# A change to a kernel

A Trainium2 kernel in Tile. Each change is traced through the code before it is run; then its result is given, and at the end why.

## The inputs

From the reference program:

~~~python
D_MODEL = 1024
BATCH = 1
SEQ = 256
DEPTH = 2
N_MIXERS = 2
NORM_EPS = 1e-6
D_RNN = 128 * round(4 * D_MODEL / (3 * 128))
LRU_BLOCKS = 16
LRU_BLOCK = D_RNN // LRU_BLOCKS
LRU_C = 8.0
CONV_WIDTH = 4
FOX_HEADS = 16
FOX_HEAD_DIM = D_MODEL // FOX_HEADS
QUERY_BLOCK = 128
PEER_HEADS = 8
PEER_KEYS = 128
PEER_EXPERTS = PEER_KEYS * PEER_KEYS
PEER_TOPK = 16
PEER_QDIM = 256
PEER_HALF = PEER_QDIM // 2
TOKEN_CHUNK = 128
DEPTH_2 = 1
D_MIX = 512
N_BRANCH = 3
GLA_HEADS = 4
GLA_DK = 64
GLA_DV = 128
GLA_RANK = 16
GLA_TAU = 16.0
GLA_CHUNK = 64
POOL_WINDOWS = (2, 4, 8, 16)
POOL_GROUPS = 4
POOL_GC = D_MIX // POOL_GROUPS
MOBA_HEADS = 8
MOBA_DH = D_MIX // MOBA_HEADS
MOBA_BLOCK = 256
MOBA_TOPK = 3
MOBA_QBLOCK = 128
D_FF = -(-8 * D_MODEL // (3 * 256)) * 256
EPS = 1e-6
NEG = -1e30
IN_SIZES = (GLA_HEADS * GLA_DK, GLA_HEADS * GLA_DK, GLA_HEADS * GLA_DV, GLA_RANK,
            GLA_HEADS * GLA_DV, D_MIX, D_MIX, D_MIX, D_MIX, N_BRANCH * D_MODEL)
def setup_inputs(seed=0):
    out = dict(first_inputs(seed))
    for name, value in second_inputs(seed + 1).items():
        if name != "x":
            out[name + "_2"] = value
    return out
def setup_inputs(seed=0):
    import zlib
    import numpy as np
    out = dict(_drawn_inputs(seed))
    spreads = {}
    factors = {'l0_lru_ra_b': 8.0,
     'l0_lru_ri_b': 7.943,
     'l0_ffn_mod_b': 3.263,
     'l1_mix_norm_g': 6.741,
     'l1_mix_mod_b': 5.074,
     'l1_fox_q_norm_g': 8.0,
     'l1_fox_k_norm_g': 8.0,
     'l1_ffn_norm_g': 2.993,
     'l1_ffn_mod_b': 3.679,
     'gla_b_g_2': 2.9}
    for name, (base, spread) in spreads.items():
        noise = np.random.default_rng([zlib.crc32(name.encode()), seed]).standard_normal(out[name].shape)
        drawn = base * np.exp(spread * noise) if base else spread * noise
        out[name] = __import__('jax').numpy.asarray(drawn.astype(out[name].dtype))
    for name, factor in factors.items():
        out[name] = (out[name] * factor).astype(out[name].dtype)
    return out
~~~

## The kernel

This version passes the check below. Parts that the changes do not touch are left out, as marked.

~~~python
from contextlib import ExitStack, nullcontext
import numpy as np
import concourse.bass as bass
import concourse.tile as tile
from concourse import mybir
F32 = mybir.dt.float32
F32R = mybir.dt.float32r
BF = mybir.dt.bfloat16
U32 = mybir.dt.uint32
AF = mybir.ActivationFunctionType
ALU = mybir.AluOpType
AX = mybir.AxisListType
P = 128
T = 256
D = 1024
NCH = 8
RT = 11
EPS = 1e-6
SLOW = 1.1
SCRATCH = 62
WAIT = 4
LAGS = 1
# ... lines 23 to 29 stand in the diff
MULS = "papadapa"
# ... lines 31 to 37 stand in the diff
NEG = -1e30
def gate_pairs():
    out = []
    for j in range(RT):
        lo, hi = (j * P) // 88 * 88, -(-((j + 1) * P) // 88) * 88
        out.append(list(range(lo // P, min(RT, -(-hi // P)))))
    return out
PAIRS = gate_pairs()
NG = 2 * sum(len(p) for p in PAIRS)
NGU = -(-NG // 8)
RANKS, CAND = [], 0
for _a0, _a1, _nb in ((0, 1, 16), (1, 2, 8), (2, 4, 5), (4, 8, 3), (8, 16, 1)):
    RANKS.append((_a0, _a1, _nb, CAND))
# ... lines 51 to 57 left out
VEC = Layout()
for _l, _n in ((0, "mix"), (0, "ffn"), (1, "mix"), (1, "ffn")):
    VEC.add(f"l{_l}_{_n}_norm_g", 8)
    VEC.add(f"l{_l}_{_n}_mod_b", 24)
for _k in range(4):
    VEC.add(f"conv_w{_k}", RT)
# ... lines 64 to 74 left out
def host_arrays(inp):
# ... lines 76 to 78 left out
    def tiles(w, n=P):
        k, m = w.shape
        return np.ascontiguousarray(
            w.reshape(k // P, P, m // n, n).transpose(2, 1, 0, 3).reshape(m // n, P, k // P * n))
# ... lines 83 to 93 left out
    vec = np.zeros((P, VEC.n), np.float32)
# ... lines 95 to 118 left out
    a["lru_in"] = tiles(f["l0_lru_in_w"][:, 2 * D:])
# ... lines 120 to 166 left out
class Eng:
# ... lines 168 to 171 left out
    def __getattr__(self, op):
        f = getattr(self.eng, op)
        def call(*args, **kw):
# ... lines 175 to 184 left out
            else:
                src = max([out] + [x for x in list(args[1:]) + list(kw.values()) if hasattr(x, "shape")],
                          key=lambda t: int(np.prod(t.shape[1:])))
# ... lines 188 to 211 left out
        self.sync = Eng(clock, "SP", nc.sync, 0, 0)
class Stream:
    RAW, SPL = 3, 4
# ... lines 215 to 224 stand in the diff
        while self.loaded <= self.split_:
            self._load()
        self.raw[self.split_], r = None, self.raw[self.split_]
        hi = self.pool.tile([P, 1024], F32R, name="whi", bufs=self.SPL)
        lo = self.pool.tile([P, 1024], F32R, name="wlo", bufs=self.SPL)
        if self.k.soonest(ACT=947, DVE=HI_DVE) == "ACT":
            self.nc.scalar.copy(hi, r)
        else:
            self.nc.vector.tensor_copy(hi, r)
        self.parts[self.split_] = (hi, lo)
        self.split_ += 1
        return lambda eng: eng.tensor_sub(lo, r, hi.bitcast(F32))
    def ahead(self, limit):
        n = min(len(self.units), limit)
        while self.split_ < min(n, self.used + self.SPL):
            lo = self._split()
            lo(self.k.lo_engine or self.k.either(1024))
            while self.loaded < min(n, self.split_ + self.RAW):
                self._load()
    def begin(self):
        los = []
        while self.split_ < min(len(self.units), self.used + self.SPL):
            los.append(self._split())
        return los
    def get(self, ahead=True, limit=None):
        if ahead:
            self.ahead(limit or len(self.units))
        p = self.parts.pop(self.used)
        self.used += 1
        return p
class Kern:
    def __init__(self, tc, a):
        self.tc, self.a = tc, a
        self.clock = Clock()
        self.nc = NC(tc.nc, self.clock)
        self.lo_engine = None
        self.mod_n = 0
        self.slots = []
    def either(self, n):
        nc, c = self.nc, self.clock
        return nc.gpsimd if c.at("POOL") + nc.gpsimd.cost(n) < c.at("DVE") + nc.vector.cost(n) else nc.vector
    def soonest(self, **cost):
        return min(cost, key=lambda e: self.clock.at(e) + cost[e])
    def copier(self, n):
        nc, c = self.nc, self.clock
        return nc.scalar.copy if c.at("ACT") + nc.scalar.cost(n) < c.at("DVE") + nc.vector.cost(n) \
            else nc.vector.tensor_copy
    def pump(self, gen, ahead=0.0):
        t = self.clock
        while max(t.at(e) for e in ("DVE", "ACT", "POOL", "DMA")) <= t.t["PE"] + ahead:
            r = next(gen, self)
            if r is self:
                return False
            if r == "wait":
                break
        return True
    def mm3(self, out, wh, wl, rh, rl, first, last):
        mm = self.nc.tensor.matmul
        mm(out, wh, rh, start=first, stop=False, skip_group_check=True)
        mm(out, wh, rl, start=False, stop=False, skip_group_check=True)
        return mm(out, wl, rh, start=False, stop=last, skip_group_check=True)
    def ps(self):
        return self.psum.tile([P, 512], F32, name="ps", bufs=4)
    def ps2(self):
        return self.psum.tile([P, 1024], F32, name="ps2", bufs=2)
    def vec(self, name, j=None, n=1):
        o, w = VEC.at[name]
        if j is None:
            return self.vecs[:, o:o + w]
        return self.vecs[:, o + j:o + j + n]
    def row_tile(self, name, bufs):
        if self.slots:
            self.slots.append(self.slots.pop(0))
            return self.slots[-1]
        return self.work.tile([P, T], F32, name=name, bufs=bufs)
    def sq_chunk(self, x, n, scale=1.0):
        nc, s = self.nc, self.sums[n % 2]
        if n < 2:
            return nc.scalar.activation(s, x, AF.Square, scale=scale)
        t = self.row_tile("sq", 2)
        i = nc.scalar.activation(t, x, AF.Square, scale=scale)
        nc.gpsimd.tensor_add(s, s, t)
        return i
    def before_norm(self, x, gs, n, c):
        nc, g = self.nc, gs[:, c:c + 1]
        nc.scalar.activation(self.hh[:, c], x[:, c], AF.Copy, scale=g)
        nc.vector.scalar_tensor_tensor(self.hl[:, c], x[:, c], g, self.hh[:, c].bitcast(F32),
                                       op0=ALU.mult, op1=ALU.subtract)
        self.last_sq = self.sq_chunk(x[:, c], n)
# ... lines 314 to 322 stand in the diff
        for t in range(2):
# ... lines 324 to 330 stand in the diff
            n = T + 2
            two = shift[:, 0:NCH, None].to_broadcast([P, NCH, 2])
            nc.scalar.copy(hx[:, :, T:], two)
            nc.vector.tensor_sub(lx[:, :, T:], two, hx[:, :, T:].bitcast(F32))
# ... lines 335 to 341 stand in the diff
            for k, c in enumerate(self.BANKS):
                s = slice(c * P, (c + 1) * P)
                for i in g:
                    with tc.issue_after(b.ins) if b is not None else nullcontext():
                        mm = self.mm3(outs[i][:, 0:n], *(t[:, s] for t in w[i]), hx[:, c, 0:n], lx[:, c, 0:n],
                                      k == 0, k == NCH - 1)
                    step += 1
                    if step == rows_at:
                        with tc.issue_after(mm.ins):
                            self.pow = r1 = self.rstd_rows(r[:, 512:])
                        for lo in los[1:2]:
                            with tc.issue_after(r1.ins):
                                lo(nc.gpsimd)
                        for lo in los[2:]:
                            lo(nc.vector)
                    if step == bcast_at:
                        with tc.issue_after(mm.ins):
                            b = self.rstd_bcast(r)
                        nc.scalar.copy(self.rb, r[:, 0:T])
            if g is groups[0]:
                with tc.issue_after(self.last_sq.ins):
                    los = self.ws.begin()
                for lo in los[:1]:
                    lo(nc.vector)
        self.normed = x, gs, shift
        return outs
    def after_early(self, outs, dst, slots):
        nc = self.nc
        x, gs, shift = self.normed
        s = slots[0][:, 0:4]
        def out(i):
            nc.vector.tensor_mul(dst[i], outs[i][:, 0:T], self.rb)
            if shift is not None:
                nc.vector.tensor_copy(s[:, i:i + 1], outs[i][:, T:T + 1])
                nc.scalar.activation(dst[i], dst[i], AF.Identity, bias=s[:, i:i + 1])
        t = slots[1:]
        for c in self.BANKS[1::2]:
            nc.scalar.activation(t[c], x[:, c], AF.Copy, scale=gs[:, c:c + 1])
        out(0)
# ... lines 381 to 391 stand in the diff
    def normed_chunk(self, r, c, xg, shift):
        t = self.row_tile("nt", 3)
        self.nc.vector.tensor_mul(t, xg[:, c], r)
        self.normed_split(t, c, shift)
    def normed_split(self, t, c, shift):
# ... lines 397 to 407 stand in the diff
        nc.scalar.activation(t, c, AF.Tanh, scale=0.5)
        nc.vector.tensor_scalar(t, t, 0.5, 0.5, op0=ALU.mult, op1=ALU.add)
        nc.vector.tensor_mul(c, c, t)
    def mod_col(self, key, bufs, c, j, queue):
        nc = self.nc
        r = bufs[self.mod_n % len(bufs)]
        self.mod_n += 1
        queue.dma_start(r, self.a[f"mod_{key}"][j])
        nc.vector.scalar_tensor_tensor(r, r, 1.0, c, op0=ALU.mult, op1=ALU.mult,
                                       accum_out=self.mods[key][:, j:j + 1])
    def mod_task(self, key, bufs, c, n0, n1, queue):
        nc = self.nc
        res = self.mods[key]
        for j in range(n0, n1):
            self.mod_col(key, bufs, c, j, queue)
            yield
        b0, _ = VEC.at[f"l{key}_mod_b"]
        nc.vector.tensor_add(res[:, n0:n1], res[:, n0:n1], self.vecs[:, b0 + n0:b0 + n1])
        if n0 < 16 <= n1:
            nc.vector.scalar_tensor_tensor(self.gs[key], res[:, 8:16], 1.0, self.vec(f"l{key}_norm_g"),
                                           op0=ALU.add, op1=ALU.mult)
# ... lines 429 to 436 stand in the diff
                self.mm3(o, wh[:, s], wl[:, s], hh[:, c], hl[:, c], c == order[0], c == order[-1])
    BANKS = (0, 2, 4, 6, 1, 3, 7, 5)
    def accumulate(self, acc, n_units, rows, done, limit=None):
        tail = 2
        for i in range(n_units - tail):
            yield i
            wh, wl = self.ws.get(limit=limit and limit(i))
            yh, yl = rows(i)
            for n in self.BANKS:
                s = slice(n * P, (n + 1) * P)
                self.mm3(acc(n), wh[:, s], wl[:, s], yh, yl, i == 0 and n % 2 == 0, False)
        last = range(n_units - tail, n_units)
        w = []
        for i in last:
            yield i
            w.append(self.ws.get(i == last[0], limit and limit(i)))
        y = [rows(i) for i in last]
        for n in self.BANKS:
            s = slice(n * P, (n + 1) * P)
            for i, (wh, wl), (yh, yl) in zip(last, w, y):
                self.mm3(acc(n), wh[:, s], wl[:, s], yh, yl, i == 0 and n % 2 == 0, i == n_units - 1)
            done(n)
    def split(self, hi, lo, src, psum=False):
        self.nc.scalar.copy(hi, src)
        n = int(np.prod(src.shape[1:]))
        (self.nc.vector if psum else self.either(n)).tensor_sub(lo, src, hi.bitcast(F32))
    def setup(self, ctx):
# ... lines 464 to 466 left out
        self.psum = ctx.enter_context(tc.tile_pool(name="psum", bufs=1, space=bass.MemoryType.PSUM))
# ... lines 468 to 470 left out
        nc.scalar.dma_start(self.vecs, a["vec"])
        self.ones = c.tile([P, 2], F32, name="ones")
        nc.vector.memset(self.ones, 1.0)
# ... lines 474 to 499 left out
        self.mods = {k: c.tile([P, 24], F32, name="mod_" + k) for k in ("0_mix", "0_ffn", "1_mix", "1_ffn")}
        self.gs = {k: m[:, 8:16] for k, m in self.mods.items()}
        self.rb = c.tile([P, T], F32, name="rb")
        self.rstd = c.tile([P, 2], F32, name="rstd")
        self.x = c.tile([P, NCH, T], F32, name="x")
        self.hx = c.tile([P, NCH, T + 2], F32R, name="hh")
        self.lx = c.tile([P, NCH, T + 2], F32R, name="hl")
        self.hh, self.hl = self.hx[:, :, 0:T], self.lx[:, :, 0:T]
        self.xdram = self.dram.tile([P, NCH * T], F32, name="xdram")
        self.gdram = self.dram.tile([P, 64, NLOW * 4], F32, name="gdram")
        self.ws = Stream(self, self.wpool, self.all_units())
# ... lines 511 to 513 left out
    def all_units(self):
        a, u = self.a, []
        def tiles(name, i0=None, i1=None):
            ap = a[name]
# ... lines 518 to 526 stand in the diff
                tiles("fox_f")
                tiles("fox_og", 0, 4)
                for nb in FOX_ORDER:
                    tiles("fox_qkv", 4 * nb, 4 * nb + 4)
                tiles("fox_og", 4)
                tiles("fox_out")
            tiles(f"pq_{l}")
            tiles(f"pu_{l}")
            for i in self.v_order():
                u.append(a[f"pv_{l}"][:, i])
        tiles("w_qk")
        tiles("w_g1")
        tiles("w_rest", 8, 16)
        tiles("w_mv")
        tiles("w_gv")
        tiles("w_rest", 4, 8)
        tiles("w_rest", 0, 4)
        tiles("w_rest", 16)
        for i in range(4):
            for n in "abc":
                tiles(f"br_{n}", i, i + 1)
        tiles("w_out")
        for i in range(22):
            u.append(a["ffn_gate"][i])
            u.append(a["ffn_up"][i])
        tiles("ffn_down")
# ... lines 553 to 556 left out
    def lru(self):
        tc, nc, a = self.tc, self.nc, self.a
        R = RT
        with tc.tile_pool(name="lru", bufs=1, side="right", reuse_waits="tile") as p, \
                tc.tile_pool(name="lruw", bufs=1, side="right", reuse_waits="tile") as self.work:
            x, hh, hl = self.x, self.hh, self.hl
            cr = p.tile([P, D], F32, name="c_rows")
            mb = [p.tile([P, D], F32, name=f"mraw{i}") for i in range(3)]
            xT = a["xT"].rearrange("p (c t) -> p c t", c=NCH)
            for c in range(0, NCH, 2):
                nc.sync.dma_start(x[:, c:c + 2], xT[:, c:c + 2])
            tmp = p.tile([P, RT, T], F32, name="xc")
            self.silu_rows(cr, tmp.rearrange("p c t -> p (c t)")[:, 0:D])
            m0 = self.mods["0_mix"]
            bias, ng = self.vec("l0_mix_mod_b"), self.vec("l0_mix_norm_g")
            gs = self.gs["0_mix"]
            self.sums = [self.work.tile([P, T], F32, name=f"sum{i}") for i in range(2)]
            for c in range(NCH):
                self.sq_chunk(x[:, c], c)
            def normed_part(c, rb):
# ... lines 577 to 579 left out
                nc.vector.scalar_tensor_tensor(gs[:, c:c + 1], m0[:, 8 + c:9 + c], 1.0, ng[:, c:c + 1],
                                               op0=ALU.add, op1=ALU.mult)
                nc.scalar.activation(xc[:, c], x[:, c], AF.Copy, scale=gs[:, c:c + 1])
                self.normed_chunk(rb, c, xc, m0)
            def background():
# ... lines 585 to 608 stand in the diff
                    self.proj(ps, hh, hl)
                if j < GB:
                    nc.scalar.activation(gb[:, j], ps, AF.Gelu)
                else:
                    nc.scalar.copy(gb[:, j], ps)
            rb = self.rb
# ... lines 615 to 617 left out
            nc.scalar.copy(rb, ps[:, 0:T])
            wide = [self.ps2() for _ in range(2)]
            acc = [t[:, k:k + 512] for t in wide for k in (0, 512)] + [self.ps() for _ in range(4)]
            def at(n):
                return acc[n // 2][:, n % 2 * T:(n % 2 + 1) * T]
            for c in range(NCH):
                normed_part(c, rb)
                w = [self.ws.get(limit=2 * c + AHEAD if c < NCH - 2 else None) for _ in range(2)]
                for n in range(16) if c < NCH - 1 else (*range(12, 16), *range(12)):
                    wh, wl = w[n // 8]
                    s = slice(n % 8 * P, (n % 8 + 1) * P)
                    self.mm3(at(n), wh[:, s], wl[:, s], hh[:, c], hl[:, c], c == 0 and n % 2 == 0, c == NCH - 1)
                    if c == NCH - 1:
                        if n < R:
                            branch_x(n, at(n))
# ... lines 633 to 641 stand in the diff
            nc.scalar.activation(v[0], v[0], AF.Exp, scale=-1.0)
            nc.vector.tensor_scalar(v[1], v[0], 2.0, None, op0=ALU.add)
            nc.vector.reciprocal(v[1], v[1])
            nc.vector.tensor_mul(v[0], v[0], v[1])
# ... lines 646 to 649 left out
                nc.vector.tensor_scalar(v[2], v[2], 2.0 / k, None, op0=ALU.add)
            nc.vector.tensor_mul(v[2], v[2], v[0])
            nc.vector.tensor_scalar(v[3], lam, -1.0, 0.0, op0=ALU.mult, op1=ALU.max)
            nc.vector.tensor_add(v[3], v[3], v[2])
# ... lines 654 to 685 stand in the diff
                self.either(T).tensor_mul(tt[:, j], tt[:, j], gb[:, j])
                self.split(yh[:, j], yl[:, j], tt[:, j])
            for j in range(R):
                gates(j)
                self.pump(bg)
                if j == SQ:
                    nc.scalar.activation(tt[:, 0:SQ + 1], tt[:, 0:SQ + 1], AF.Sqrt)
            nc.scalar.activation(tt[:, SQ + 1:], tt[:, SQ + 1:], AF.Sqrt)
            for j in range(SQ + 1):
                state(j)
            for j in range(GB, R):
                branch_g(j)
                self.pump(bg)
            if GB < R:
                nc.scalar.activation(gb[:, GB:], gb[:, GB:], AF.Gelu)
            for j in range(SQ + 1, R):
                state(j)
            rows = [ri[:, 0, j] for j in range(10)]
            self.slots, self.sums = rows[2:], rows[:2]
            self.finish(R, lambda i: (yh[:, i], yl[:, i]), m0, self.gs["0_ffn"], bg)
            self.slots = []
            ps = self.early(x, self.gs["0_ffn"], self.mods["0_ffn"])
            for _ in bg:
# ... lines 709 to 711 left out
    def finish(self, n, rows, m, gs, bg=None, step=None):
        nc, x = self.nc, self.x
        acc = [self.ps2() for _ in range(2)]
        def at(c):
            return acc[c // 4][:, (c % 4) * T:(c % 4 + 1) * T]
        def done(c):
            nc.vector.scalar_tensor_tensor(x[:, c], at(c), m[:, 16 + c:17 + c], x[:, c], op0=ALU.mult, op1=ALU.add)
            self.before_norm(x, gs, self.BANKS.index(c), c)
        for i in self.accumulate(at, n, rows, done):
            if step is not None:
                step(i)
            if bg is not None:
                self.pump(bg)
            if i == n - 3:
                for _ in bg or ():
                    pass
    def peer(self, l, ps, gs, shift=None, tasks=None):
        tc, nc, a = self.tc, self.nc, self.a
        key = f"{l}_ffn"
        m = self.mods[key]
        x, hh, hl = self.x, self.hh, self.hl
        xf = x.rearrange("p c t -> p (c t)")
        NL = NLOW
        with tc.tile_pool(name="W", bufs=1, side="right", reuse_waits="tile") as wp:
# ... lines 736 to 780 left out
            def heads(h, t):
# ... lines 782 to 801 left out
                def slots(s):
# ... lines 803 to 845 left out
            def onehots(oh):
# ... lines 847 to 849 left out
                def make(i):
# ... lines 851 to 857 left out
                    for s in range(2):
                        n = 2 * i + s
                        e = {"a": "ACT", "d": "DVE", "p": "POOL"}[MULS[n % len(MULS)]]
                        if e == "ACT":
                            for k in range(2):
                                nc.scalar.activation(gg[:, k, s], B[:, k], AF.Copy,
                                                     scale=tp[:, 2 + s, 2 * i + k:2 * i + k + 1])
                        else:
                            (nc.vector if e == "DVE" else nc.gpsimd).tensor_mul(gg[:, :, s], B, tok(2 + s))
                    waiting.append((i, A, gg))
                def use():
                    i, A, gg = waiting.pop(0)
# ... lines 870 to 899 left out
            with tc.tile_pool(name="oh", bufs=1, side="right", reuse_waits="tile") as oh:
# ... lines 901 to 964 left out
            order = self.v_order()
            with tc.tile_pool(name="vp", bufs=1, side="right", reuse_waits="tile") as vp:
# ... lines 967 to 995 left out
        for _ in range(3):
# ... lines 997 to 1003 left out
        ps = [self.ps(), self.ps()]
# ... lines 1005 to 1042 left out
    def rows_proj(self, out, n):
        wh, wl = self.ws.get()
        for c in range(2):
            for t in range(2):
                k = 2 * n + c
                s = slice(c * 512, (c + 1) * 512)
                q = slice(t * P, (t + 1) * P)
                self.mm3(out[:, t * 512:(t + 1) * 512], self.hh[:, k, q], self.hl[:, k, q], wh[:, s], wl[:, s],
                         k == 0, k == NCH - 1)
    def fox(self, ps):
        tc, nc = self.tc, self.nc
        x, hh, hl = self.x, self.hh, self.hl
        key = "1_mix"
        m = self.mods[key]
        with tc.tile_pool(name="fox", bufs=1, side="right", reuse_waits="tile") as p, \
                tc.tile_pool(name="foxw", bufs=1, side="right", reuse_waits="tile") as self.work:
            qk = p.tile([P, 16, T], F32, name="qk")
            v = p.tile([P, 2, D], F32, name="v")
            og = p.tile([P, NCH, T], F32, name="og")
            pT = p.tile([P, 8, 6, P], F32, name="pT")
            raw = p.tile([P, 2, 2, D], F32, name="raw_qk")
            o = p.tile([P, 2, D], F32, name="o")
            sums = p.tile([P, 2, 16], F32, name="sums")
            rsum = p.tile([P, 2, 16], F32, name="rsum")
            identr = p.tile([P, P], F32R, name="identr")
# ... lines 1068 to 1074 stand in the diff
                for g in (64, 96):
# ... lines 1076 to 1088 stand in the diff
            nc.scalar.activation(w, w, AF.Ln, scale=0.5, bias=self.half)
            nc.vector.scalar_tensor_tensor(z, z, 0.0, w, op0=ALU.min, op1=ALU.add)
            nc.vector.tensor_tensor_scan(cum, self.ones[:, 0:1].to_broadcast([P, T]), z, 0.0, op0=ALU.mult, op1=ALU.add)
            one = self.ones[:, 0:1].to_broadcast([P, T])
            nc.scalar.copy(nck, cum)
            nc.vector.tensor_copy(cq[0:64], one[0:64])
            nc.scalar.copy(cq[64:96], nck[64:96].bitcast(F32))
            nc.vector.tensor_sub(cq[96:], cum[96:], nck[96:].bitcast(F32))
            nc.vector.tensor_sub(nck[32:64], nck[32:64].bitcast(F32), cum[32:64])
            nc.scalar.activation(nck[0:32], nck[0:32].bitcast(F32), AF.Copy, scale=-1.0)
            nc.vector.tensor_copy(nck[64:], one[64:])
# ... lines 1100 to 1102 left out
            oh = p.tile([P, NCH, T], F32R, name="oh")
            ol = p.tile([P, NCH, T], F32R, name="ol")
            def turn(hf):
                hs = slice(8 * hf, 8 * hf + 8)
# ... lines 1107 to 1109 left out
                for g in range(2):
                    for t in range(2):
                        r = raw[:, g, t, 512 * hf:512 * hf + 512].rearrange("p (h e) -> p h e", e=64)
# ... lines 1113 to 1115 left out
                for g in range(2):
                    for c0 in (4 * hf, 4 * hf + 2):
                        ps = self.ps()
                        for c in range(2):
                            for t in range(2):
                                nc.tensor.transpose(ps[:, (2 * c + t) * P:(2 * c + t + 1) * P],
                                                    raw[:, g, t, (c0 + c) * P:(c0 + c + 1) * P], self.ident)
                        nc.scalar.activation(qk[:, 8 * g + c0:8 * g + c0 + 2].rearrange("p c t -> p (c t)"), ps,
                                             AF.Copy, scale=gains[:, g:g + 1])
                        yield
            def bias(h, qb, out, nk):
                c = self.work.tile([P, P], F32R, name="cqh", bufs=4)
                q = slice(qb * P, (qb + 1) * P)
                nc.vector.tensor_scalar(c, cq[:, q].bitcast(F32), sel[:, h:h + 1], None, op0=ALU.mult)
                nc.tensor.matmul(out, c, nck[:, 0:nk], start=False, stop=False, skip_group_check=True)
# ... lines 1131 to 1233 left out
        ps = self.ps()
# ... lines 1235 to 1245 left out
        self.nc.scalar.activation(tmp, ps, AF.Tanh, scale=0.5)
        self.nc.vector.scalar_tensor_tensor(out, tmp, 1.0, ps, op0=ALU.add, op1=ALU.mult)
    def block2(self, ps, out):
        tc, nc, a = self.tc, self.nc, self.a
        x, hh, hl = self.x, self.hh, self.hl
        with tc.tile_pool(name="mixed", bufs=1, side="right", reuse_waits="tile") as mp:
            ps = self.mixers(mp, ps)
        with tc.tile_pool(name="ffn", bufs=1, side="right", reuse_waits="tile") as p, \
                tc.tile_pool(name="ffnw", bufs=1, side="right", reuse_waits="tile") as self.work:
            self.ffn(p, ps, out)
    def mixers(self, mp, ps):
        tc, nc, a = self.tc, self.nc, self.a
        x, hh, hl = self.x, self.hh, self.hl
        p = mp
        with ExitStack() as ctx:
            self.work = ctx.enter_context(tc.tile_pool(name="mixw", bufs=1, side="right", reuse_waits="tile"))
# ... lines 1262 to 1265 left out
            gates = p.tile([P, 24, T], F32, name="gates")
# ... lines 1267 to 1269 left out
            with tc.tile_pool(name="mixin", bufs=1, side="right", reuse_waits="tile") as q:
                self.branches(q, ps, wg2, wpool, gates, ya, yb, yc)
                nc.scalar.dma_start(x.rearrange("p c t -> p (c t)"), self.xdram)
            p2 = ctx.enter_context(tc.tile_pool(name="mixout", bufs=1, side="right", reuse_waits="tile"))
            mh = p2.tile([P, NCH, T], F32R, name="mh")
            ml = p2.tile([P, NCH, T], F32R, name="ml")
            f = p2.tile([P, NCH, T], F32, name="f")
            for u in range(4):
                t = []
                for b, y in enumerate((ya, yb, yc)):
                    wh, wl = self.ws.get()
                    ps = self.ps()
                    for n in range(2):
                        for c in range(4):
                            s = slice(c * T + n * P, c * T + (n + 1) * P)
                            self.mm3(ps[:, n * T:(n + 1) * T], wh[:, s], wl[:, s], y[0][:, c], y[1][:, c],
                                     c == 0, c == 3)
                    g = gates[:, 8 * b + 2 * u:8 * b + 2 * u + 2].rearrange("p c t -> p (c t)")
                    nc.vector.scalar_tensor_tensor(g, g, 1.0, ps, op0=ALU.add, op1=ALU.mult)
                    t.append(g)
                for g in t[1:]:
                    self.either(512).tensor_add(t[0], t[0], g)
                c = slice(2 * u, 2 * u + 2)
                self.split(mh[:, c], ml[:, c], gates[:, c])
            rows = [gates[:, j] for j in range(10)]
            self.slots, self.sums = rows[2:], rows[:2]
# ... lines 1296 to 1307 stand in the diff
                    nc.vector.tensor_mul(f[:, c], f[:, c], ps[:, :T])
                added = self.either(T).tensor_add(x[:, c], f[:, c], x[:, c]) if MIX_ADD else nc.vector.tensor_add(x[:, c], f[:, c], x[:, c])
                self.before_norm(x, self.vec("norm_ffn_pre_2"), n, c)
            self.slots = []
            return self.early(x, self.vec("norm_ffn_pre_2"), how=MIX_HOW)
    def branches(self, p, ps, wg2, wpool, gates, ya, yb, yc):
        nc = self.nc
        hh, hl = self.hh, self.hl
        def tile(name, *shape, dt=F32):
            return p.tile([P, *shape], dt, name=name)
        chains = []
        def step():
            for c in list(chains):
                if next(c, self) is self:
                    chains.remove(c)
        def cols(dst, scale=None, fn=AF.Copy):
            n = dst.shape[1]
            ps = self.ps2()
            for i in range(n):
                self.proj(ps[:, i * T:(i + 1) * T], hh, hl)
                step()
            ps = ps[:, :n * T].rearrange("p (n t) -> p n t", n=n)
            if scale is None:
                nc.scalar.copy(dst, ps)
            else:
                nc.scalar.activation(dst, ps, fn, scale=scale)
        there = set()
# ... lines 1335 to 1341 stand in the diff
            dm = self.work.tile([P, 2 * P], F32, name="sq", bufs=2)
            nc.vector.tensor_scalar(dm, di, 0.0, NEG, op0=ALU.is_gt, op1=ALU.mult)
            nc.vector.tensor_add(dist, di, dm)
            masks = tile("masks", 7, 64)
            bi = self.work.tile([P, T], F32, name="nt", bufs=3)[:, 0:64]
# ... lines 1347 to 1349 left out
                               channel_multiplier=-1, allow_small_or_imprecise_dtypes=True)
                nc.vector.tensor_scalar(masks[:, k], bi, 0.0, 0.125, op0=ALU.is_le, op1=ALU.mult)
                nc.vector.scalar_tensor_tensor(masks[:, k], bi, float(-w), masks[:, k], op0=ALU.is_gt, op1=ALU.mult)
# ... lines 1353 to 1359 stand in the diff
            qd = [tile(f"qd{k}", 2, T) for k in range(2)]
            for t in kd + qd:
                nc.gpsimd.memset(t, 0.0)
# ... lines 1363 to 1365 left out
            sums, rsum = tile("sums", 2, 8), tile("rsum", 2, 8)
            gf = gates.rearrange("p n t -> p (n t)")
# ... lines 1368 to 1372 left out
            pp = gates[:, 14:18]
# ... lines 1374 to 1380 left out
            nc.vector.tensor_scalar(gain, self.vec("gla_norm_2"), 0.5, None, op0=ALU.mult)
# ... lines 1382 to 1384 left out
        def decay():
            za, zb = far
            for i in range(2):
                ps = self.ps()
                nc.tensor.matmul(ps[:, :T], wg2[:, i * P:(i + 1) * P], g1[0:16, 0], start=True, stop=True)
                nc.scalar.activation(za[:, i], ps[:, :T], AF.Identity, bias=self.vec("gla_b_g_2", i))
            nc.scalar.activation(zb, za, AF.Abs)
            nc.scalar.activation(zb, zb, AF.Tanh, scale=0.5)
            nc.scalar.activation(zb, zb, AF.Ln, scale=0.5, bias=self.half)
            nc.vector.scalar_tensor_tensor(za, za, 0.0, zb, op0=ALU.min, op1=ALU.add)
            one = self.ones[:, 0:1].to_broadcast([P, T])
# ... lines 1396 to 1398 left out
        def level(n, w):
# ... lines 1400 to 1403 left out
            nc.gpsimd.tensor_tensor(pairs(e), b, b[:, :, w - 1:w].to_broadcast([P, 256 // w, 2 * w]), op=ALU.subtract)
# ... lines 1405 to 1431 left out
        def gla():
# ... lines 1433 to 1456 left out
            for h in range(5):
                if h < 4:
# ... lines 1459 to 1464 left out
                    sq.append(self.work.tile([P, T], F32, name="sq", bufs=2))
# ... lines 1466 to 1476 left out
            for h in range(4):
# ... lines 1478 to 1483 left out
                self.split(ya[0][:, h], ya[1][:, h], oT[:, h])
# ... lines 1485 to 1489 left out
        def moba():
            for i in range(2):
                for qb in range(2):
                    yield from self.scores(i, qb, mqk[:, 0:4], mqk[:, 4:8], pT, sums, bias)
            nc.vector.reciprocal(rsum.rearrange("p t h -> p (t h)"), sums.rearrange("p t h -> p (t h)"))
# ... lines 1495 to 1506 left out
        def pool():
            for g in range(5):
                if g:
                    ps = self.ps()
                    nc.tensor.matmul(ps[:, :T], wpool[:, (g - 1) * P:g * P], pp[:, g - 1], start=True, stop=True)
                    sc = self.vec("pool_scale_2", g - 1)
                    nc.scalar.activation(yb[0][:, g - 1], ps[:, :T], AF.Copy, scale=sc)
                    nc.vector.scalar_tensor_tensor(yb[1][:, g - 1], ps[:, :T], sc, yb[0][:, g - 1].bitcast(F32),
                                                   op0=ALU.mult, op1=ALU.subtract)
                if g < 4:
# ... lines 1517 to 1523 left out
                    nc.vector.scalar_tensor_tensor(pp[:, g], src[:, 16:], 1.0 / w, up[:, g, 16:], op0=ALU.mult,
                                                   op1=ALU.subtract)
                    nc.vector.tensor_mul(pp[:, g, 0:w - 1], src[:, 16:16 + w - 1], cnt[:, 0:w - 1])
                    nc.vector.tensor_sub(pp[:, g, 0:w - 1], pp[:, g, 0:w - 1], up[:, g, 16:16 + w - 1])
# ... lines 1528 to 1534 stand in the diff
        cols(mqk[:, 0:4], 0.125)
        cols(mqk[:, 4:8])
        chains.append(moba())
        for name, dst in (("mv", mv), ("gv", gv)):
# ... lines 1539 to 1542 left out
            nc.scalar.copy(dst, ps.rearrange("p (t c) -> p t c", t=2))
            there.add(name)
        cols(up[:, :, 16:])
        chains.append(pool())
        ps = self.ps2()
        for i in range(4):
            self.proj(ps[:, i * T:(i + 1) * T], hh, hl)
            step()
        sf = sil.rearrange("p n t -> p (n t)")
        nc.scalar.activation(sf, ps, AF.Tanh, scale=0.5)
        nc.vector.scalar_tensor_tensor(sf, sf, 1.0, ps, op0=ALU.add, op1=ALU.mult)
        there.add("sil")
        for n in range(0, 24, 4):
            cols(gates[:, n:n + 4], 0.5, AF.Tanh)
        while chains:
            step()
    def ffn(self, p, ps, out):
        tc, nc, a = self.tc, self.nc, self.a
        x, hh, hl = self.x, self.hh, self.hl
# ... lines 1562 to 1567 left out
        first = [self.work.tile([P, T], F32, name="first", bufs=4) for _ in ps]
        rows = [t[:, k // 4, k % 4 * T:(k % 4 + 1) * T] for t in (res, xn) for k in range(8)]
        self.after_early(ps, first, rows)
        def unit():
            if first:
                return first.pop(0)
            ps = self.ps()[:, :T]
            self.proj(ps, hh, hl)
            return ps
        for n in range(22):
            s = self.work.tile([P, T], F32, name="s", bufs=2)
# ... lines 1579 to 1591 left out
        ss = p.tile([P, 2, 2], F32, name="ss")
# ... lines 1593 to 1630 left out
        ps = k.lru()
# ... lines 1632 to 1637 left out
        ps = k.peer(0, ps, k.gs["1_mix"], k.mods["1_mix"], late)
        if phases < 3:
            return
        ps = k.fox(ps)
        if phases < 4:
            return
        ps = k.peer(1, ps, k.vec("norm_mix_pre_2"))
# ... lines 1645 to 1659 left out
~~~

## The check

Each version is built for the chip and then run in the instruction-level simulator with its race detector on. The run must end, and the outputs must be finite and agree with the reference within bounds. A version can fail by a data race, a semaphore race, a deadlock, NaN or inf, wrong values, a read of memory that it has not written, or a refusal by the build. The simulator fills memory that was never written with NaN and refuses most reads of bytes that still belong to an earlier tile. Tile gives a tile its slot at its first write; tiles of one tag take their slots in the order in which the code first writes them, while other ready work may be reordered; a deadlock over slots is found when the kernel is built.

## Change 1, to the kernel above

~~~diff
--- before.py
+++ after.py
@@ -23,7 +23,7 @@
 OHB = (2, 3)
 ENDS = 9
 BC = 1
-GB = 9
+GB = 11
 AHEAD = 4
 SQ = 5
 HI_DVE = 1500
@@ -31,7 +31,11 @@
 FOX_ORDER = (0, 2, 1, 3, 4, 5)
 FOX_STEPS = 2
 LAST = 2
-MIX_HOW = (((0,), (1,), (2,), (3,)), 12, 18)
+XB = 3
+GW_AT = 15
+GW_N = 2
+BG_AT = 15
+MIX_HOW = (((0,), (1,), (2,), (3,)), 12, 20)
 MIX_ORD = True
 MIX_ADD = False
 HOW = (((0,), (1,), (2,), (3,)), 12, 18)
@@ -215,10 +219,10 @@
     def __init__(self, k, pool, units):
         self.k, self.nc, self.pool, self.units = k, k.nc, pool, units
         self.loaded = self.split_ = self.used = 0
-        self.raw, self.parts = {}, {}
+        self.raw, self.parts, self.loads = {}, {}, []
     def _load(self):
         r = self.pool.tile([P, 1024], F32, name="raw", bufs=self.RAW)
-        self.nc.sync.dma_start(r, self.units[self.loaded])
+        self.loads.append(self.nc.sync.dma_start(r, self.units[self.loaded]).ins)
         self.raw[self.loaded] = r
         self.loaded += 1
     def _split(self):
@@ -314,9 +318,9 @@
     def rstd_rows(self, ss):
         nc, r = self.nc, self.rstd
         for t in range(2):
-            for k in range(2):
-                nc.tensor.matmul(ss[:, t:t + 1], self.sums[k][:, t * P:(t + 1) * P], self.ones[:, 0:1],
-                                 start=k == 0, stop=k == 1)
+            for k, s in enumerate(self.sums):
+                nc.tensor.matmul(ss[:, t:t + 1], s[:, t * P:(t + 1) * P], self.ones[:, 0:1],
+                                 start=k == 0, stop=k == len(self.sums) - 1)
         nc.vector.tensor_scalar(r, ss[:, 0:2], 1.0 / D, EPS, op0=ALU.mult, op1=ALU.add)
         return nc.gpsimd.tensor_tensor(r, r, self.mhalf.to_broadcast([P, 2]), op=ALU.pow)
     def rstd_bcast(self, b):
@@ -324,7 +328,7 @@
             mm = self.nc.tensor.matmul(b[:, t * P:(t + 1) * P], self.rstd[:, t:t + 1].to_broadcast([P, P]), self.ident,
                                        start=True, stop=True)
         return mm
-    def early(self, x, gs, shift=None, how=HOW):
+    def early(self, x, gs, shift=None, how=None):
         nc, tc, hx, lx = self.nc, self.tc, self.hx, self.lx
         n = T
         if shift is not None:
@@ -335,7 +339,7 @@
         outs = [self.ps() for _ in range(4)]
         r, b = self.ps2(), None
         w, step = {}, 0
-        groups, rows_at, bcast_at = how
+        groups, rows_at, bcast_at = how or HOW
         for g in groups:
             for i in g:
                 w[i] = self.ws.get(False)
@@ -381,11 +385,12 @@
         out(1)
         for k, c in enumerate(self.BANKS):
             if k % 2:
-                nc.gpsimd.tensor_mul(t[c], t[c], self.rb)
+                h = nc.gpsimd.tensor_mul(t[c], t[c], self.rb)
             else:
                 nc.vector.scalar_tensor_tensor(t[c], x[:, c], gs[:, c:c + 1], self.rb, op0=ALU.mult, op1=ALU.mult)
         for c in self.BANKS:
-            self.normed_split(t[c], c, shift)
+            h2 = self.normed_split(t[c], c, shift)
+        self.h_there = h.ins, h2.ins
         out(2)
         out(3)
         self.clock.level()
@@ -397,11 +402,11 @@
         nc, hh, hl = self.nc, self.hh, self.hl
         if shift is None:
             nc.scalar.copy(hh[:, c], t)
-            nc.vector.tensor_sub(hl[:, c], t, hh[:, c].bitcast(F32))
+            return nc.vector.tensor_sub(hl[:, c], t, hh[:, c].bitcast(F32))
         else:
             s = shift[:, c:c + 1]
             nc.scalar.activation(hh[:, c], t, AF.Identity, bias=s)
-            nc.vector.scalar_tensor_tensor(hl[:, c], t, s, hh[:, c].bitcast(F32), op0=ALU.add, op1=ALU.subtract)
+            return nc.vector.scalar_tensor_tensor(hl[:, c], t, s, hh[:, c].bitcast(F32), op0=ALU.add, op1=ALU.subtract)
     def silu_rows(self, c, t):
         nc = self.nc
         nc.scalar.dma_start(c, self.a["c"].to_broadcast([P, D]))
@@ -429,8 +434,9 @@
         yield
     def proj(self, out, hh, hl):
         self.proj_many([out], hh, hl)
-    def proj_many(self, outs, hh, hl, order=range(NCH), ahead=True):
+    def proj_many(self, outs, hh, hl, ahead=True):
         w = [self.ws.get(ahead) for _ in outs]
+        order = self.BANKS
         for c in order:
             s = slice(c * P, (c + 1) * P)
             for o, (wh, wl) in zip(outs, w):
@@ -518,9 +524,7 @@
             for i in range(*(slice(i0, i1).indices(ap.shape[0]))):
                 u.append(ap[i])
         tiles("lru_in_rows")
-        tiles("lru_in", 0, GB - 5)
-        tiles("lru_gate")
-        tiles("lru_in", GB - 5)
+        tiles("lru_in")
         tiles("lru_out")
         for l in range(2):
             if l == 1:
@@ -585,24 +589,22 @@
                 yield from self.mod_task("0_mix", mb, cr, 16, 24, nc.sync)
                 yield from self.mod_task("0_ffn", mb, cr, 0, 16, nc.sync)
             bg = background()
-            xb = p.tile([P, R, 3 + T], F32, name="xb")
+            xb = p.tile([P, XB, 3 + T], F32, name="xb")
             nc.vector.memset(xb[:, :, 0:3], 0.0)
             xc = tmp
-            xh = p.tile([P, R, T], F32R, name="xh")
-            xl = p.tile([P, R, T], F32R, name="xl")
+            gw = p.tile([P, NGU, 1024], F32, name="gw")
             gb = p.tile([P, R, T], F32, name="gb")
             ri = p.tile([P, 2, R, T], F32, name="ri")
             tt = p.tile([P, R, T], F32, name="tt")
             yh = p.tile([P, R, T], F32R, name="yh")
             yl = p.tile([P, R, T], F32R, name="yl")
             def branch_x(j, ps):
-                nc.scalar.copy(xb[:, j, 3:], ps)
+                nc.scalar.copy(xb[:, j % XB, 3:], ps)
                 nc.scalar.activation(xc[:, j], ps, AF.Identity, scale=self.vec("conv_w3", j),
                                      bias=self.vec("conv_b", j))
                 for k in range(3):
-                    nc.vector.scalar_tensor_tensor(xc[:, j], xb[:, j, k:k + T], self.vec(f"conv_w{k}", j),
+                    nc.vector.scalar_tensor_tensor(xc[:, j], xb[:, j % XB, k:k + T], self.vec(f"conv_w{k}", j),
                                                    xc[:, j], op0=ALU.mult, op1=ALU.add)
-                self.split(xh[:, j], xl[:, j], xc[:, j])
             def branch_g(j, ps=None):
                 if ps is None:
                     ps = self.ps()[:, :T]
@@ -633,9 +635,15 @@
                         else:
                             branch_g(n - R, at(n))
             self.clock.level()
+            gu = iter(range(NGU))
             for j in range(5, GB):
                 branch_g(j)
-                self.pump(bg)
+                at_load = self.ws.loads[min(GW_AT + j - 5, len(self.ws.loads) - 1)]
+                with tc.issue_after(at_load):
+                    for u in [u for u, _ in zip(gu, range(NGU if j == GB - 1 else GW_N))]:
+                        nc.sync.dma_start(gw[:, u], a["lru_gate"][u])
+                with tc.issue_after(self.ws.loads[min(BG_AT + j - 5, len(self.ws.loads) - 1)]):
+                    self.pump(bg)
             v = [p.tile([P, R], F32, name=f"sp{i}") for i in range(4)]
             lam = self.vec("lambda")
             nc.scalar.activation(v[0], lam, AF.Abs)
@@ -654,32 +662,25 @@
             c1 = p.tile([P, R], F32, name="c1")
             c2 = p.tile([P, R], F32, name="c2")
             nc.vector.tensor_scalar(c1, v[3], -4.0, None, op0=ALU.mult)
-            nc.vector.tensor_scalar(c2, v[3], 4.0, None, op0=ALU.mult)
+            nc.vector.tensor_scalar(c2, v[3], 2.0, None, op0=ALU.mult)
             hb = p.tile([P, 2, R], F32, name="hb")
             nc.vector.tensor_scalar(hb[:, 0], self.vec("ra_b"), 0.5, None, op0=ALU.mult)
             nc.vector.tensor_scalar(hb[:, 1], self.vec("ri_b"), 0.5, None, op0=ALU.mult)
             gate_n = [0]
-            unit = [None]
             def gates(j):
                 for g in range(2):
                     ps = self.ps()
                     for n, i in enumerate(PAIRS[j]):
-                        k = gate_n[0] % 8
-                        if k == 0:
-                            unit[0] = self.ws.get()
+                        u, k = divmod(gate_n[0], 8)
                         gate_n[0] += 1
-                        wh, wl = unit[0]
-                        s = slice(k * P, (k + 1) * P)
-                        self.mm3(ps[:, :T], wh[:, s], wl[:, s], xh[:, i], xl[:, i],
-                                 n == 0, n == len(PAIRS[j]) - 1)
+                        nc.tensor.matmul(ps[:, :T], gw[:, u, k * P:(k + 1) * P], xc[:, i],
+                                         start=n == 0, stop=n == len(PAIRS[j]) - 1)
                     nc.scalar.activation(ri[:, g, j], ps[:, :T], AF.Tanh, scale=0.5, bias=hb[:, g, j:j + 1])
                 nc.scalar.activation(tt[:, j], ri[:, 0, j], AF.Tanh, scale=c2[:, j:j + 1], bias=c2[:, j:j + 1])
                 nc.scalar.activation(ri[:, 0, j], ri[:, 0, j], AF.Exp, scale=c1[:, j:j + 1], bias=c1[:, j:j + 1])
-                q = self.work.tile([P, T], F32, name="asq", bufs=2)
-                nc.scalar.activation(q, ri[:, 0, j], AF.Square)
-                nc.vector.scalar_tensor_tensor(tt[:, j], q, 1.0, tt[:, j], op0=ALU.add, op1=ALU.mult)
                 nc.gpsimd.tensor_scalar(ri[:, 1, j], ri[:, 1, j], 0.5, 0.5, op0=ALU.mult, op1=ALU.add)
                 nc.gpsimd.tensor_mul(ri[:, 1, j], ri[:, 1, j], xc[:, j])
+                nc.vector.scalar_tensor_tensor(ri[:, 1, j], ri[:, 0, j], 1.0, ri[:, 1, j], op0=ALU.add, op1=ALU.mult)
             def state(j):
                 self.either(T).tensor_mul(ri[:, 1, j], ri[:, 1, j], tt[:, j])
                 nc.vector.tensor_tensor_scan(tt[:, j], ri[:, 0, j], ri[:, 1, j], 0.0, op0=ALU.mult, op1=ALU.add)
@@ -1068,7 +1069,14 @@
             mask = p.tile([P, P], F32R, name="mask")
             sel = p.tile([P, 16], F32, name="sel")
             gains = p.tile([P, 2], F32, name="gains")
-            with tc.issue_after(self.pow.ins):
+            z = p.tile([P, T], F32, name="z")
+            w = p.tile([P, T], F32, name="w")
+            cum = p.tile([P, T], F32, name="cum")
+            cq = p.tile([P, T], F32R, name="cq")
+            nck = p.tile([P, T], F32R, name="nck")
+            slots = raw.rearrange("p g t (c n) -> p (g t c) n", n=T)
+            self.after_early(ps, [z] + [og[:, j] for j in range(3)], [slots[:, j] for j in range(9)])
+            with tc.issue_after(self.h_there[0]), tc.issue_after(self.h_there[1]):
                 nc.vector.tensor_copy(identr, self.ident)
                 nc.vector.tensor_scalar(mask, self.iota_f, self.iota_p, NEG, op0=ALU.is_gt, op1=ALU.mult)
                 nc.vector.tensor_add(sel, self.ident[:, 0:16], self.ident[:, 32:48])
@@ -1076,13 +1084,6 @@
                     nc.vector.tensor_add(sel, sel, self.ident[:, g:g + 16])
                 nc.vector.tensor_scalar(gains[:, 0:1], self.vec("fox_qg"), 0.125, None, op0=ALU.mult)
                 nc.vector.tensor_copy(gains[:, 1:2], self.vec("fox_kg"))
-            z = p.tile([P, T], F32, name="z")
-            w = p.tile([P, T], F32, name="w")
-            cum = p.tile([P, T], F32, name="cum")
-            cq = p.tile([P, T], F32R, name="cq")
-            nck = p.tile([P, T], F32R, name="nck")
-            slots = raw.rearrange("p g t (c n) -> p (g t c) n", n=T)
-            self.after_early(ps, [z] + [og[:, j] for j in range(3)], [slots[:, j] for j in range(9)])
             nc.scalar.activation(z, z, AF.Identity, bias=self.vec("fox_fb"))
             nc.scalar.activation(w, z, AF.Abs)
             nc.scalar.activation(w, w, AF.Tanh, scale=0.5)
@@ -1296,12 +1297,17 @@
             for c in range(NCH):
                 ps = self.ps()
                 self.proj(ps[:, :T], mh, ml)
-                self.sq_chunk(ps[:, :T], c, 0.5)
+                if c < NCH - 1:
+                    self.sq_chunk(ps[:, :T], c, 0.5)
+                else:
+                    self.sums.append(gates[:, 10])
+                    nc.scalar.activation(self.sums[2], ps[:, :T], AF.Square, scale=0.5)
                 nc.vector.tensor_scalar(f[:, c], ps[:, :T], self.vec("norm_mix_post_2", c), 0.5, op0=ALU.mult,
                                         op1=ALU.mult)
             ps = self.ps()
             self.rstd_rows(ps[:, T:])
             self.rstd_bcast(ps)
+            self.sums.pop()
             added = None
             for n, c in enumerate(self.BANKS):
                 with tc.issue_after(added.ins) if n > 1 and MIX_ORD else nullcontext():
@@ -1335,7 +1341,9 @@
         def need(*what):
             while not there.issuperset(what):
                 yield
-        with self.tc.issue_after(self.pow.ins):
+        gq, gk = tile("gq", 2, T), tile("gk", 2, T)
+        self.after_early(ps, [gq[:, 0], gq[:, 1], gk[:, 0], gk[:, 1]], [gates[:, j] for j in range(9)])
+        with self.tc.issue_after(self.h_there[0]), self.tc.issue_after(self.h_there[1]):
             di = self.work.tile([P, 2 * P], F32, name="nh", bufs=2)
             nc.gpsimd.iota(di, pattern=[[1, 2 * P]], base=-P, channel_multiplier=-1, allow_small_or_imprecise_dtypes=True)
             dist = tile("dist", 2 * P, dt=F32R)
@@ -1353,7 +1361,6 @@
             cnt = tile("cnt", 16)
             nc.vector.tensor_scalar(cnt, self.iota_f[:, 0:16], 1.0, None, op0=ALU.add)
             nc.vector.reciprocal(cnt, cnt)
-            gq, gk = tile("gq", 2, T), tile("gk", 2, T)
             B = tile("B", 2, T)
             far = [tile(f"far{k}", 2, T) for k in range(2)]
             kd = [tile(f"kd{k}", 2, T) for k in range(2)]
@@ -1528,7 +1535,6 @@
                 yield
                 yield
         self.PBUFS = 1
-        self.after_early(ps, [gq[:, 0], gq[:, 1], gk[:, 0], gk[:, 1]], [gates[:, j] for j in range(9)])
         cols(g1)
         chains.append(gla())
         nc.scalar.dma_start(self.xdram, self.x.rearrange("p c t -> p (c t)"))
~~~

### Trace

1. The hunks, in the diff's order.
   - Constants: `GB` goes from 9 to 11. `XB`, `GW_AT`, `GW_N` and `BG_AT` are new, and `MIX_HOW` broadcasts at step 20.
   - `Stream`: a `loads` list keeps each stream DMA's instruction.
   - `rstd_rows`: loops over however many `sums` exist.
   - `early`: `how=None` resolves to `HOW`.
   - `after_early` and `normed_split`: instructions are returned and kept in `h_there`.
   - `proj_many`: contraction order becomes `BANKS`.
   - `all_units`: `lru_in` becomes one run, and `lru_gate` leaves the stream.
   - `lru` tiles: `xb` shrinks to 3 rows, `xh`/`xl` go, and `gw` `[P, NGU, 1024]` F32 comes.
   - `branch_g` loop: DMAs fill `gw`, and two `issue_after` blocks are added.
   - `gates`: plain F32 matmuls from `gw` and `xc`; `c2` is halved; the square tile `asq` goes.
   - `fox`: `after_early` moves ahead of the constants.
   - `mixers`: a third sum in `gates[:, 10]`.
   - `branches`: `gq`, `gk` and `after_early` move up.

2. `GB = 11`. The row units cover 2048 columns, which is 11 x blocks and 5 g blocks. `w[:, 2 * D:]` leaves 2816 - 2048 = 768 columns, so 6 units. `for j in range(5, GB)` consumes j = 5..10, also 6. `range(GB, R)` is empty and `GB < R` is false, so no projection asks for a further unit. The stream stays aligned, because `gates` no longer calls `self.ws.get()`.

3. `xb` as a ring: does block 3 overwrite row 0 too early? `xb[:, j % XB, 3:]` for j = 3 writes the row that the three multiply-adds of j = 0 read. All are accesses to one tile, and Tile tracks write-after-read on it. Columns 0:3 are set by the memset over all three rows and never rewritten. The suspicion closes.

4. Space in the `lru` pools.
   - `xb` goes from 11·259·4 = 11396 to 3·259·4 = 3108 bytes per partition.
   - `xh` and `xl` free 22528, and `asq` frees 2048.
   - `gw` adds NGU·4096.
   - `PAIRS` has 2 entries for j = 0 (blocks 0–1), 3 for each of j = 1..9 and 2 for j = 10. That makes 31, so `NG` = 62 and `NGU` = 8.
   - `gw` is therefore 32768. The net is 32768 - 8288 - 22528 - 2048 = -96 bytes, so there is no growth.

5. Indices into `gw`. `u, k = divmod(gate_n[0], 8)` runs from (0, 0) to 61, giving (7, 5), so u reaches 7 and stays inside the 8 units. The first trip, j = 0, reads unit 0, k = 0..3. At j = 2, g = 1, the counts are 2·2 + 2·3 + 3 = 13 to 15, which is unit 1. At j = 3, g = 0, counts 16 to 18 read unit 2, k = 0..2. Every one of the eight units is read.

6. Who writes those units? The only writer is `nc.sync.dma_start(gw[:, u], a["lru_gate"][u])`, over `[u for u, _ in zip(gu, range(NGU if j == GB - 1 else GW_N))]` with `gu = iter(range(NGU))` shared across trips. Does each trip take exactly two items? `zip` asks its first iterator first.
   - j = 5: it takes 0 with 0 and 1 with 1. Then it draws 2 from `gu` and finds `range(2)` ended, so 2 is discarded.
   - j = 6: it takes 3 and 4, then draws and discards 5.
   - j = 7: it takes 6 and 7. The next draw from `gu` ends the zip.
   - j = 8, 9 and 10: `gu` is exhausted and the lists are empty. The catch-all `range(NGU)` at j = 10 has nothing left.

   The units written are 0, 1, 3, 4, 6 and 7. Units 2 and 5 get no DMA.

7. Does another line fill units 2 and 5? `gw` is named only in its allocation, in this DMA and in the matmul. It is created inside `lru` and not handed to any other printed function. The lines left out inside `lru` are unchanged parts, which cannot name the new tile. So `nc.tensor.matmul(ps[:, :T], gw[:, u, k * P:(k + 1) * P], xc[:, i], ...)` at j = 3, g = 0 reads 512-byte columns of unit 2 that nothing wrote. No schedule changes this, since the DMA does not exist.

8. What follows from that read: by the check's rule never-written memory holds NaN, so `ps`, then `ri[:, 0, 3]`, `tt` and everything after would carry it. The read itself comes before the NaN result.

9. Operand rules for the new matmul. Both operands are F32 in SBUF, and the output is 256 fp32 columns of one bank. `start` is true at n = 0 and false after, and each (j, g) group has its own `ps` tile, so no second group clears its bits. The Trainium skill's page on PSUM states that the first matmul of a group clears the written bits of the bank and the rest accumulate, which is what happens here.

10. The `issue_after` edges. `at_load` is `loads[min(15 + j - 5, len - 1)]`, an instruction already traced, so each edge points backwards. The edges apply only to SP instructions, and the `bg` DMAs are on `nc.sync`. No cycle is formed.

11. The arithmetic in `gates`. With y = -log a, the old code formed tanh(y)(1 + a²) = 1 - a². Halving `c2` gives tanh(y/2) = (1 - a)/(1 + a). After the square root, multiplying by (1 + a) gives sqrt((1 - a)(1 + a)). `ri[:, 0, j]` already holds a from the Exp when the new `scalar_tensor_tensor` reads it. The values agree.

12. `proj_many` begins and ends on `order[0]` and `order[-1]` of `BANKS`, a permutation of 0..7, so each contraction is complete and started once.

13. `mixers`: `rows` takes `gates[:, 0..9]`, and the third sum uses row 10, written by the Square at c = 7 before `rstd_rows`. `self.sums.pop()` restores two sums before `before_norm`. The `start`/`stop` flags follow `len(self.sums)`. This closes.

14. `fox` and `branches`: `z`, `og`, `raw`, `gq`, `gk` and `gates` are allocated before the moved `after_early`. `h_there` holds the last GpSimd multiply and the last VectorE split, both traced before the constants that are queued behind them. `normed_split` returns on both branches. Nothing fails here.

15. Weighing: the certain fault is the dropped items in `zip(gu, ...)`, which leaves `gw[:, 2]` and `gw[:, 5]` unwritten while `gates(3)` reads unit 2. It is met in the first phase, on every schedule. The forecast is a read of never-written memory, with NaN as its consequence if the simulator reports the result instead.

Verdict before the run: it reads memory that it has not written, or goes out of bounds (chance of passing: 3 in 100).

### Result

The version read memory that it had not written, or went out of bounds.

~~~text
RuntimeError: Attempt to read data for sbuf tensor gw_151 (id: 39) accessed memory that's uninitialized
~~~

## Trying a fix

Step 6 found this: `zip(gu, range(GW_N))` draws and discards an item of `gu` per full trip, so units 2 and 5 of `gw` get no DMA. The message's uninitialized tensor `gw_151` is that tile. A repair can ask the bounded range first, so that `gu` loses nothing.

~~~diff
--- before.py
+++ after.py
@@ -641,5 +641,5 @@
                 at_load = self.ws.loads[min(GW_AT + j - 5, len(self.ws.loads) - 1)]
                 with tc.issue_after(at_load):
-                    for u in [u for u, _ in zip(gu, range(NGU if j == GB - 1 else GW_N))]:
+                    for _, u in zip(range(NGU if j == GB - 1 else GW_N), gu):
                         nc.sync.dma_start(gw[:, u], a["lru_gate"][u])
                 with tc.issue_after(self.ws.loads[min(BG_AT + j - 5, len(self.ws.loads) - 1)]):
~~~

With the range first, trips j = 5 to 8 take units 0-1, 2-3, 4-5 and 6-7, so all eight are written before `gates` is traced and no index exceeds 7. The tile's size is unchanged. The remaining risk is a second fault that the early stop hid, such as plain F32 gate values outside the bounds. The trace closed the printed candidates, so passing is likely. Chance of passing: 85 in 100.

The patched version passed the check.

The run confirms the cause and the new argument order, though not on a chip. The patch cures the fault: all eight units are loaded, and no order is added. It gives up nothing, keeping the batches, the plain F32 matmuls and both `issue_after` blocks. No other printed loop shares an iterator this way. The cause's "per full trip" is inexact: j = 7 takes 6 and 7 and discards nothing.

## Why change 1 failed

The deciding rule is Python's argument order in `zip`, read from the code: the first iterator is asked before the second can end the loop. The refusal of unwritten bytes is the check's. Before the change, gate weights came through `self.ws.get()`, which hands out each unit of the stream in turn and skips none.

A chip would be harmed too: by the code, two units of gate weights never reach SBUF, so those matmuls would multiply leftover bytes.

The trace in hindsight. The forecast of the trace was right, by the true cause. Step 6 decided it by running `zip` trip by trip; step 7 found no other writer, and its first read, j = 3 at g = 0, recounts correctly as count 16 (4 counts for j = 0, then 6 each for j = 1 and 2).

`NG` = 62, `NGU` = 8 and the net -96 bytes recount correctly.

Step 10 stands: each edge points to a load already traced, and the `bg` DMAs are on `nc.sync`. The failing run stopped at the uninitialized read and tested nothing after it. The patched version passed with the rest of the change in place, so no second fault lay behind the first under this check; no other hunk was tested alone.

Step 7 rested partly on left-out lines of `lru`, which as unchanged parts cannot name the new tile. The pass, with only the loop changed, agrees with that.

To carry over. When a change hands out DMA loads in batches from a shared iterator through `zip`, list the indices drawn on each trip, any lost one included, and compare them with every index that the consumer reads.
